# A change to a kernel

A Trainium2 kernel in raw Bass. Each change is traced through the code before it is run; then its result is given, and at the end why.

## The inputs

From the reference program:

~~~python
D_MODEL = 1024
BATCH = 1
SEQ = 128
DEPTH = 1
DEC_BATCH = 1
DEC_SEQ = 512
PAST_LEN = 128
GRID_W = 64
H_ATT = 8
HEAD_DIM = 64
D_ATT = H_ATT * HEAD_DIM
D_HYENA = 512
D_MIX = D_ATT + D_HYENA
D_IN = 3 * D_ATT + 3 * D_HYENA
NA_ROWS = 8
NA_COLS = 16
Q_BLOCK = 128
SHORT_CONV = 3
FILTER_BANDS = 16
EMB_DIM = 1 + 2 * FILTER_BANDS
FILTER_FF = 64
DECAY_TARGET = 1e-2
FAST_DECAY_PCT = 0.3
SLOW_DECAY_PCT = 1.5
MIN_DECAY = math.log(DECAY_TARGET) / SLOW_DECAY_PCT
MAX_DECAY = math.log(DECAY_TARGET) / FAST_DECAY_PCT
N_GROUPS = 4
EXPERTS_PER_GROUP = 4
N_EXPERTS = N_GROUPS * EXPERTS_PER_GROUP
TOP_K = 2
D_EXPERT = 512
N_MOD = 6
EPS = 1e-6
NEG_INF = -1e30
kernel_name = "hybrid_na_hyena_hmoe_diffusion_step"
f32 = jnp.float32
~~~

The reference program's inputs, by name, type and shape:

~~~text
x_prompt: float32 [1, 128, 1024]
x_sample: float32 [1, 512, 1024]
cache_k: float32 [1, 1, 128, 8, 64]
cache_v: float32 [1, 1, 128, 8, 64]
c: float32 [1, 1024]
c_ctx: float32 [1024]
w_ada: float32 [1, 1024, 6144]
b_ada: float32 [1, 6144]
norm1_g: float32 [1, 1024]
w_in: float32 [1, 1024, 3072]
rpb: float32 [1, 8, 15, 31]
conv_w: float32 [1, 3, 1536]
conv_b: float32 [1, 1536]
filt_w1: float32 [1, 33, 64]
filt_b1: float32 [1, 64]
filt_w2: float32 [1, 64, 64]
filt_b2: float32 [1, 64]
filt_w3: float32 [1, 64, 1024]
filt_freq: float32 [1, 64]
hyena_skip: float32 [1, 512]
gnorm_att: float32 [1, 512]
gnorm_hyena: float32 [1, 512]
w_out: float32 [1, 1024, 1024]
norm2_g: float32 [1, 1024]
router_grp_w: float32 [1, 1024, 4]
router_grp_b: float32 [1, 4]
router_exp_w: float32 [1, 1024, 16]
router_exp_b: float32 [1, 16]
w_gate: float32 [1, 16, 1024, 512]
w_up: float32 [1, 16, 1024, 512]
w_down: float32 [1, 16, 512, 1024]
final_g: float32 [1024]
~~~

## The kernel

This version passes the check below. Parts that the changes do not touch are left out, as marked.

~~~python
import math
from contextlib import ExitStack
import numpy as np
import concourse.bass as bass
from concourse import mybir
F32 = mybir.dt.float32
F16 = mybir.dt.float16
F32R = mybir.dt.float32r
I32 = mybir.dt.int32
U32 = mybir.dt.uint32
ALU = mybir.AluOpType
ACT = mybir.ActivationFunctionType
AX = mybir.AxisListType.X
P = 128
D = 1024
KT = D // P
LAT, CTX = 512, 128
TOK = LAT + CTX
NT = TOK // P
CT = NT - 1
H, DH = 8, 64
CH = 512
CB = CH // P
GRID_W, NA_ROWS, NA_COLS = 64, 8, 16
ROWS = LAT // GRID_W
FF, EMB = 64, 33
NG, EPG = 4, 4
NE = NG * EPG
FE = 512
EPS = 1e-6
TWO_PI = 2.0 * math.pi
ROUND = 1.5 * 2.0 ** 23
PI_A = float(np.float32(6.28125))
PI_B = float(np.float32(np.float32(1.9353071795e-3) * 1.0))
PI_B = float(np.floor(PI_B * 2 ** 22) / 2 ** 22)
PI_C = float(np.float32(TWO_PI - PI_A - PI_B))
CAP = 128
BASE = 2048
QW = 1024
HALVES = 2
WQ, WK, WV, WX0, WX1, WVH = range(6)
HY = [WVH, WX1, WX0]
ADA_GROUPS, ADA_PARTS = 3, 4
AW = 2048
QUAD = 32
def key_tiles(b):
    return [t for t in (b - 1, b, b + 1) if 0 <= t < CT] if b < CT else []
PAIRS = H // 2
def heads(v):
    return 2 * v, 2 * v + 1
STEPS = PAIRS * NT + 9
FILL = {2: [("wh", 0, 0)], 3: [("wh", 1, 0)], 4: [("wh", 2, 0)], 5: [("wh", 3, 0)], 6: [("wh", 0, 1)],
# ... lines 53 to 56 left out
ROUTE_BEHIND_VALUES = {PAIRS * NT: 2}
ROUTER_STEP = 9
SUMS = [f for v in range(STEPS) for f in FILL.get(v, ()) if f[0] != "h2"]
LATE_STEP = PAIRS * NT + 1
ADDED = {f: i + 1 for i, f in enumerate(SUMS)}
def fillers_out(v):
    if v == LATE_STEP:
        return []
    return (FILL[v - 1] if v == LATE_STEP + 1 else []) + FILL.get(v, [])
def stat_of(v):
    return v // PAIRS - 1 if v > PAIRS and v % PAIRS == 2 and v // PAIRS <= NT else None
def psum_jobs():
    jobs = []
    turn = [0, 0]
    def add(name, eng, bank=None):
        if bank is None:
            bank = turn[0] % 6
            turn[0] += 1
        jobs.append((name, bank, eng))
    def add_route(b):
        for g in range(2):
            add(("xrT", b, g), "act", 5 + turn[1] % 2)
            turn[1] += 1
        add(("rt", b), "dve", 7)
# ... lines 81 to 158 left out
JOBS = psum_jobs()
JOB = {name: i for i, (name, _, _) in enumerate(JOBS)}
ORD = {}
LATER = {("ast", NT - 1): ("wa", NT - 1, 0)}
# ... lines 163 to 167 left out
LOADS = [(("ada", 0, 0), 0), (("ada", 0, 1), 1), (("ada", 0, 2), 2), (("ada", 0, 3), 3), (("win", WVH), 0),
# ... lines 169 to 171 left out
CHUNKS = [c for c, _ in LOADS]
IN_SLOT = [s for _, s in LOADS]
NRING = 4
NCH = len(CHUNKS)
CHUNK = {c: i for i, c in enumerate(CHUNKS)}
ARRIVED = [16 * IN_SLOT[:i + 1].count(IN_SLOT[i]) for i in range(NCH)]
ESLOTS = 6
ESLOT = [1, 2, 0, 3, 4, 5]
PROJ = [(w, CHUNK[("win", w)]) for w in HY + [WQ, WK, WV]]
WIN_KB = [[167, 171, 140, 125], [182, 186, 190, 194], [167, 171, 140, 178],
          [188, 192, 167, 171], [178, 182, 188, 192], [0, 4, 8, 12]]
HYROW = range(3)
HALF = LAT // 2
FRONT = 3 * P
# ... lines 186 to 199 left out
LAST_JOB = last_jobs()
def program(nc, a, outs):
    ctx = ExitStack()
    with ctx:
        def sb(name, shape, dt=F32):
            return ctx.enter_context(nc.sbuf_tensor(name, shape, dt))
        def sem(name):
            return ctx.enter_context(nc.semaphore(name))
        bank = [ctx.enter_context(nc.psum_tensor(f"bank{i}", [P, 512], F32)) for i in range(8)]
        KB = 256
        def part(name, kb, shape, dt=F32R):
            if not kb:
                with nc.sbuf_tensor(name, shape, dt) as t:
                    return t
            with nc.sbuf_tensor(name + "_before", [P, int(kb * KB)], F32), nc.sbuf_tensor(name, shape, dt) as t:
                return t
# ... lines 216 to 219 left out
        WP = [[part(f"WP{c}{r}", kb, [P, QW]) for r, kb in enumerate(kbs)] for c, kbs in enumerate(WIN_KB)]
        WH = part("WH", 128, [P, HALVES, 4, QW])
        slot_kb = [0, 16, 32, 48, 164, 180]
        slot = [part(f"slot{i}", kb, [P, 4 * QW], F32)[:, :] for i, kb in enumerate(slot_kb)]
        WL = [part(f"WL{i}", kb, [P, 4, QW]) for i, kb in enumerate(slot_kb)]
        big = sb("big", [P, 198 * KB])
        def at(kb, *shape):
            n = int(np.prod(shape))
            v = big[:, int(kb * KB):int(kb * KB) + n]
            if len(shape) == 1:
                return v
            names = "abcd"[:len(shape)]
            return v.rearrange(f"p ({' '.join(names)}) -> p {' '.join(names)}",
                               **{x: s for x, s in zip(names[1:], shape[1:])})
# ... lines 234 to 245 left out
        UW = 644
# ... lines 247 to 251 left out
        SD = at(0, 2, 2, 2, CH)
# ... lines 253 to 259 left out
        V = at(114.25, NT, CH)
# ... lines 261 to 264 left out
        PT = at(8, 2, 4, P)
# ... lines 266 to 285 left out
        wdiag = at(84, NT - 1, 2, P)
        ident = sb("ident", [P, P])
        b_buf = [at(176, 512), at(186, 512), at(186, 512)]
        mrow = [at(134, 512), at(145, 512), at(145, 512)]
# ... lines 290 to 307 left out
        A = sb("assigned_to", [P, NT, NE], F16)
# ... lines 309 to 324 left out
        SETS = NG + 1
# ... lines 326 to 341 left out
        m_dram = nc.dram_tensor("m_scratch", [2, 6 * D], F32).ap()
        h2_dram = nc.dram_tensor("h2_scratch", [TOK, D], F32).ap()
        rs_dram = nc.dram_tensor("r_scratch", [2, NG + NE], F32).ap()
        y_dram = nc.dram_tensor("y_scratch", [2 * TOK, D], F32).ap()
# ... lines 346 to 360 left out
        act_chain, dve_chain, pool_chain = sem("act_chain"), sem("dve_chain"), sem("pool_chain")
# ... lines 362 to 408 left out
        f_cmb, f_rt, f_ok, f_out = sem("f_cmb"), sem("f_rt"), sem("f_ok"), sem("f_out")
        def full(eng, *name):
            eng.wait_ge(pe_full, JOB[name] + 1)
            return bank[JOBS[JOB[name]][1]]
        def have(eng, *name):
            eng.wait_ge(drained[JOBS[JOB[name]][2]], ORD[name])
        def drain(ins, *name):
            return ins.then_inc(drained[JOBS[JOB[name]][2]], 1)
        def wait_past(eng, sema, count):
            if not isinstance(count, int) or count > 0:
                eng.wait_ge(sema, count)
        def win_high(act, c, r):
            i = PROJ[c][1]
            act.wait_ge(chunk_in[IN_SLOT[i]], ARRIVED[i])
            act.copy(WP[c][r][:, :], slot[IN_SLOT[i]][:, r * QW:(r + 1) * QW]).then_inc(wp_high, 1)
        def win_low(dve, c, r):
            i = PROJ[c][1]
            dve.wait_ge(wp_high, 4 * c + r + 1)
            dve.tensor_tensor(WL[IN_SLOT[i]][:, r, :], slot[IN_SLOT[i]][:, r * QW:(r + 1) * QW],
                              WP[c][r][:, :].bitcast(F32), ALU.subtract).then_inc(wp_low, 1)
        def expert_steps(eng, p, step):
            for m in range(3):
                step(p, m // 2, m % 2, m)
            with eng.Fori(1, pairs - 2) as i:
                step(p, i, 1)
                step(p, i + 1, 0)
            for m in range(NE - 3, NE + 1):
                step(p, m // 2, m % 2, m)
        def quarter(s, w, r):
            return slot[ESLOT[3 * s + w]][:, r * QW:(r + 1) * QW]
        def high_half(w, s):
            return s if w == 0 else 1 - s
        def wait_pv(eng, u):
            if u % H == H - 1:
                full(eng, "o", u // H)
            else:
                eng.wait_ge(pv_ok, u // H * (H - 1) + u % H + 1)
        def turned_x(act, b, halves=range(2)):
            for g in halves:
                bk = full(act, "xrT", b, g)
                if b >= 1:
                    full(act, "rt", b - 1)
                drain(act.copy(xrT[:, 4 * g:4 * g + 4, :].rearrange("p a b -> p (a b)"), bk[:, :]), "xrT", b, g)
        def chunk_src(c):
            if c[0] == "tables":
                return a["dft"]
            if c[0] == "ada":
                return a["w_ada"][c[2] * 2 * P:(c[2] + 1) * 2 * P, c[1] * AW:(c[1] + 1) * AW].rearrange("(k p) n -> p k n", p=P)
            w = {"win": a["w_in"], "wout": a["w_out"]}[c[0]]
            return w[:, c[1] * 512:(c[1] + 1) * 512].rearrange("(k p) n -> p k n", p=P)
        def chunk_view(i):
            return slot[IN_SLOT[i]].rearrange("p (k n) -> p k n", n=AW if CHUNKS[i][0] == "ada" else 512)
# ... lines 461 to 463 left out
        def _(sp):
            sp.dma_start(net, a["net"]).then_inc(in_mlp, 16)
            sp.dma_start(mw3.rearrange("p a n -> p (a n)"), a["w3"]).then_inc(in_w3, 16)
            def load_chunk(i):
                before = [j for j in range(i) if IN_SLOT[j] == IN_SLOT[i]]
                if before:
                    c = CHUNKS[before[-1]]
                    if c[0] == "ada" and c[2] < ADA_PARTS - 1:
                        sp.wait_ge(ada_used, c[1] * (ADA_PARTS - 1) + c[2] + 1)
                    else:
                        full(sp, *LAST_JOB[before[-1]])
                src = chunk_src(CHUNKS[i])
                if len(src.shape) == 2:
                    src = src.rearrange("p (k n) -> p k n", n=512)
                sp.dma_start(chunk_view(i), src).then_inc(chunk_in[IN_SLOT[i]], 16)
            load_chunk(0)
            sp.dma_start(dec, a["dec"].rearrange("(t p) n -> p t n", p=P)).then_inc(in_dec, 16)
# ... lines 481 to 493 left out
            for c in range(2):
                for kind, row in enumerate((4, 3)):
                    sp.dma_start(mcol2[:, kind, :, c:c + 1],
                                 m_dram[c:c + 1, row * D:(row + 1) * D].rearrange("a (k p) -> p k a", p=P),
                                 allow_slow_non_contiguous=True).then_inc(mcol2_in, 16)
            have(sp, "rsh")
            sp.dma_start(rs_dram, rshift[:, :]).then_inc(rshift_out, 16)
# ... lines 501 to 505 left out
            def load_weights(j, e, s, ended=None):
                if ended is not None:
                    sp.wait_ge(used[j], ended * 4)
                w, n = (wg, wu, wd)[j], 512 if j < 2 else 1024
                src = w[bass.ds(e, 1), :, :] if not isinstance(e, int) else w[e:e + 1, :, :]
                src = src.rearrange("a (k p) n -> p (a k) n", p=P)
                sp.dma_start(slot[ESLOT[3 * s + j]].rearrange("p (k n) -> p k n", n=n), src)\
                  .then_inc(ew_in[3 * s + j], 16)
            def load_expert(e, s, ended):
                for j in range(3):
                    load_weights(j, e, s, ended)
# ... lines 517 to 527 left out
            def ahead(e, s):
                for j in range(2):
                    load_weights(j, e, s, e - 1)
# ... lines 531 to 557 left out
        def _(pool):
            n_chain = [0]
            def link(ins):
                n_chain[0] += 1
                ins.then_inc(pool_chain, 1)
                pool.wait_ge(pool_chain, n_chain[0])
            pool.memset(scond[:, :, :], 0.0).then_inc(scond_ok, 1)
            link(pool.memset(ident[:, :], 0.0))
            link(pool.affine_select(out=ident[:, :], in_=ident[:, :], compare_op=ALU.not_equal, fill=1.0,
                                    base=0, pattern=[[-1, P]], channel_multiplier=1))
            link(pool.memset(ones[:, :], 1.0))
# ... lines 569 to 585 left out
            def rows_of(dst, c, v, s_in):
                pool.dma_start(dst, m_dram[c:c + 1, v * D:(v + 1) * D].rearrange("a n -> (a n)")
                               .partition_broadcast(P)).then_inc(s_in, 16)
            def bias(u):
# ... lines 590 to 594 left out
                for j, t in enumerate(kts):
                    dt = t - b + 1
                    out = Tm[:, u % 3, P * (1 + j):P * (2 + j)].rearrange("p (r c) -> p r c", c=NA_COLS)
                    in1 = base[:, h, :, dt * NA_COLS:(dt + 1) * NA_COLS]
                    in0 = maskb[:, kind, dt * NA_COLS:(dt + 1) * NA_COLS].unsqueeze(1)\
                        .broadcast_to([P, NA_ROWS, NA_COLS])
                    last = pool.tensor_tensor(out, in0, in1, ALU.subtract)
                last.then_inc(tm_ok, 1)
            def add_up(f):
                _, b, n = f
                if ADDED[f] == 1:
                    pool.wait_ge(in_x, 16)
                have(pool, *f)
                cols = slice(n * 512, (n + 1) * 512)
                pool.tensor_tensor(x[:, b, cols], x[:, b, cols], wtmp[:, (ADDED[f] - 1) % 2, :], ALU.add).then_inc(wt2_ok, 1)
            def store_h2(b):
                pool.wait_ge(h2_ok, 2 * b + 2)
                pool.dma_start(h2_dram[b * P:(b + 1) * P, :], h2[:, b % 2, :]).then_inc(h2_out[b % 2], 16)
# ... lines 613 to 635 left out
            def gather(n, s):
                pool.wait_ge(idx_ok, n + 1)
                wait_past(pool, xgT_full, n * 2 - 2)
                pool.sem_inc(gather_go, 1)
                pool.indirect_dma_start(out=xg[:, s, :], out_offset=None, in_=h2_dram,
                                        in_offset=bass.IndirectOffsetOnAxis(ap=idx[:, s, 0:1].bitcast(U32), axis=0),
                                        bounds_check=TOK - 1, oob_is_err=False)\
                    .then_inc(xg_in[s], 16)
            def scatter(n, s):
                pool.wait_ge(sidx_ok, n + 1)
                pool.wait_ge(y_cpA, n + 1)
                pool.wait_ge(y_cpD, n + 1)
                pool.sem_inc(gather_go, 1)
                pool.indirect_dma_start(out=y_dram, out_offset=bass.IndirectOffsetOnAxis(ap=sidx[:, s:s + 1].bitcast(U32), axis=0),
                                        in_=yout[:, s, :], in_offset=None, bounds_check=2 * TOK - 1,
                                        oob_is_err=False).then_inc(y_out[s], 16)
            def load_tail():
                for c in range(2):
                    pool.dma_start(gt2[:, c, :], m_dram[c:c + 1, 5 * D:6 * D].rearrange("a n -> (a n)")
                                   .partition_broadcast(P)).then_inc(tail_in, 16)
                pool.dma_start(fg, a["fg"].partition_broadcast(P)).then_inc(tail_in, 16)
            def one_pass(p, then=None):
                for s in range(2):
                    gather(p * NE + s, s)
                if then is not None:
                    then()
                expert_steps(pool, p, step)
                for s in range(2):
                    pool.wait_ge(y_out[s], (p + 1) * (pairs * 16))
            def step(p, i, s, m=None):
                n = (i + p * pairs) * 2 + s
                if m is None or m + 2 < NE:
                    gather(n + 2, s)
                if m != 0:
                    scatter(n - 1, 1 - s)
# ... lines 671 to 678 left out
        def _(act):
            n_chain = [0]
            def link(ins):
                n_chain[0] += 1
                ins.then_inc(act_chain, 1)
                act.wait_ge(act_chain, n_chain[0])
# ... lines 685 to 689 left out
            def load_bias(g):
                act.dma_start(b_buf[g], a["b_ada"][g]).then_inc(b_in[g], 16)
# ... lines 692 to 741 left out
            def conv_input(c, cb):
                b = full(act, "hy", c, cb)
                if c == 0 and cb == 0:
                    act.wait_ge(strip_ok, 3)
                if c > 0:
                    act.wait_ge(conv_ok, (c - 1) * CB + cb + 1)
                dst = ustrip[:, cb, 1:1 + LAT].rearrange("p (r b c) -> p b r c", r=ROWS, c=NA_COLS)
                drain(act.copy(dst[:, 0:CT - 1], b[:, 0:FRONT].rearrange("p (b r c) -> p b r c", r=ROWS, c=NA_COLS)), "hy", c, cb)
                if c == 1:
                    full(act, "hyp", 0, 1)
                if c < 2 or cb < 2:
                    win_high(act, c + 1, cb)
# ... lines 754 to 784 left out
            def store_rows(g):
                for q in range(4):
                    n = (4 * g + q) * 512
                    act.dma_start(m_dram[:, n:n + 512], mrow[g][q * QUAD:q * QUAD + 2, :]).then_inc(m_out[g - 1], 16)
# ... lines 789 to 791 left out
            def hyena_gain():
                act.wait_ge(hyo_ok, CB)
                for cb in range(CB):
                    act.activation(sq[:, cb, :], hyoT[:, cb, :], ACT.Square).then_inc(hsq_ok, 1)
                act.wait_ge(hsq_ok, CB)
                for cb in range(CB):
                    act.activation(hyoT[:, cb, :], hyoT[:, cb, :], ACT.Copy, scale=chn[:, 1, cb:cb + 1]).then_inc(hg_ok, 1)
# ... lines 799 to 830 left out
            def exps(u):
                b, h = u // H, u % H
                n = P * (1 + len(key_tiles(b)))
                have(act, "s", u)
                if u >= 4:
                    full(act, "pt", u - 4)
                act.activation(pr[:, u % 4, 0:n], sc[:, u % 4, 0:n], ACT.Exp, bias=nmx[:, u % 4:u % 4 + 1], scale=-1.0,
                               accum_out=rsum[:, u % 4:u % 4 + 1]).then_inc(p_ok, 1)
            def probs_turned(u):
                nk = 1 + len(key_tiles(u // H))
                b = full(act, "pt", u)
                if u >= 2:
                    wait_pv(act, u - 2)
                drain(act.copy(PT[:, u % 2, 0:nk, :].rearrange("p a b -> p (a b)"), b[:, 0:nk * P]), "pt", u)
            def att_squares(b):
                have(act, "o", b)
                act.activation(osq, oraw[:, b % 2], ACT.Square).then_inc(osq_ok, 1)
            def x1_square(b):
                act.wait_ge(wt2_ok, ADDED[("wa", b, 1)])
                act.activation(sq_out, x[:, b, :], ACT.Square, scale=1.0 / 32.0,
                               accum_out=ss[:, 0, b:b + 1]).then_inc(x1_sq, 1)
            def last_x1_square(half, dst, done):
                act.wait_ge(x1_ok, half + 1)
                act.activation(sq_out[:, half * 512:(half + 1) * 512], x[:, NT - 1, half * 512:(half + 1) * 512], ACT.Square,
                               scale=1.0 / 32.0, accum_out=dst).then_inc(done, 1)
# ... lines 856 to 891 left out
            def rest_of_routing():
                act.wait_ge(route_e, 1)
                act.activation(g_exp, g_arg, ACT.Exp).then_inc(route_a, 1)
                act.wait_ge(route_e, 2)
                act.activation(e_exp, e_arg, ACT.Exp).then_inc(route_a, 1)
                act.wait_ge(h2_out[0], 16 * 3)
                act.wait_ge(h2_out[1], 16 * 2)
            def high_parts(w, n, s, freed, count, quarters=range(4)):
                act.wait_ge(ew_in[3 * s + w], (n - s) * 8 + 16)
                for r in quarters:
                    if freed is not None:
                        wait_past(act, freed, count + (r + 1))
                    act.copy(WH[:, high_half(w, s), r, :], quarter(s, w, r)).then_inc(high_ok[w], 1)
            def rows_high(n):
                for g in range(2):
                    act.wait_ge(xgT_full, n * 2 + (g + 1))
                    act.copy(xgTh[:, 4 * g:4 * g + 4, :].rearrange("p a b -> p (a b)"), bank[g][:, :]).then_inc(xh_ok, 1)
            def step(p, i, s, m=None):
                n = (i + p * pairs) * 2 + s
# ... lines 911 to 916 left out
                if m != NE:
                    act.wait_ge(used[0], n * 4 + 4)
                    wait_past(act, hid_ok, n)
                    act.activation(sil, bank[2][:, :], ACT.Silu).then_inc(sil_ok, 1)
                if m != 0:
                    act.wait_ge(hidT_full, n)
                    act.copy(hidTh[:, :, :].rearrange("p a b -> p (a b)"), bank[4][:, :]).then_inc(hh_ok, 1)
                    if m != NE:
                        high_parts(2, n - 1, 1 - s, used[0], n * 4)
# ... lines 926 to 932 left out
                if m != 0:
                    act.wait_ge(used[2], n * 4)
                    wait_past(act, y_out[1 - s], (n - 1 - (1 - s)) * 8)
                    act.copy(yout[:, 1 - s, 0:512], bank[5][:, :]).then_inc(y_cpA, 1)
            full(act, "rt", NT - 1)
            def one_pass(p, then=None):
                wait_past(act, used[2], p * (NE * 4))
                high_parts(0, p * NE, 0, None, 0)
                if then is not None:
                    then()
                rows_high(p * NE)
                act.wait_ge(route_ok, 1)
                expert_steps(act, p, step)
# ... lines 946 to 950 left out
            for t in range(1, NT):
                for k in range(2):
                    act.activation(wdiag[:, t - 1, k, :], ident[:, :], ACT.Copy,
                                   scale=wts[:, k, t:t + 1]).then_inc(wdiag_ok, 1)
            for t in range(NT + 1):
# ... lines 956 to 964 left out
        def _(dve):
            n_chain = [0]
            def link(ins):
                n_chain[0] += 1
                ins.then_inc(dve_chain, 1)
                dve.wait_ge(dve_chain, n_chain[0])
# ... lines 971 to 1015 left out
            def fold(job, kt, odd, dst):
                for ri in range(2):
                    b = full(dve, job, kt, ri, 0)
                    have(dve, job, kt, ri, 1)
                    dve.tensor_tensor(dst[:, 0, ri, :], b[:, :], odd[:, kt, ri, :], ALU.add)
                    drain(dve.tensor_tensor(dst[:, 1, ri, :], b[:, :], odd[:, kt, ri, :], ALU.subtract), job, kt, ri, 0)
# ... lines 1022 to 1030 left out
            dve.scalar_tensor_tensor(out=mcol[:, 0], in0=mraw, scalar=1.0,
                                     in1=g1c[:, :].unsqueeze(2).broadcast_to([P, KT, 2]),
                                     op0=ALU.add, op1=ALU.mult).then_inc(mcol_ok, 1)
            dve.wait_ge(mcol_ok, 1)
            fold("kf", 1, kodd, K[:, 1])
            def input_low(k):
                dve.wait_ge(hTh_ok, k + 1)
                part = (slice(None), k, slice(0, LAT)) if k < KT else (slice(None), slice(None), slice(LAT, TOK))
                dve.tensor_tensor(hTl[part], hT[part], hTh[part].bitcast(F32), ALU.subtract).then_inc(hTl_ok, 1)
# ... lines 1040 to 1137 left out
            def scores(u):
                b = full(dve, "s", u)
                n = P * (1 + len(key_tiles(u // H)))
                if u >= 4:
                    dve.wait_ge(p_ok, u - 3)
                if u < CT * H:
                    dve.wait_ge(tm_ok, u + 1)
                else:
                    dve.wait_ge(tm_ok, CT * H)
                drain(dve.tensor_tensor_reduce(sc[:, u % 4, 0:n], b[:, 0:n], Tm[:, u % 3, 0:n], 1.0, 3.0e38,
                                               ALU.add, ALU.min, nmx[:, u % 4:u % 4 + 1]), "s", u)
            def normed(u):
                n = P * (1 + len(key_tiles(u // H)))
                c = slice(u % 4, u % 4 + 1)
                dve.wait_ge(p_ok, u + 1)
                link(dve.reciprocal(rinv[:, c], rsum[:, c]))
                dve.tensor_scalar(pr[:, u % 4, 0:n], pr[:, u % 4, 0:n], rinv[:, c], None, ALU.mult).then_inc(pn_ok, 1)
            def out_tile(b):
                bk = full(dve, "o", b)
                if b >= 2:
                    dve.wait_ge(osq_ok, b - 1)
                r = oraw[:, b % 2]
                drain(dve.tensor_copy(r.rearrange("p a n -> p (a n)"), bk[:, :]), "o", b)
                if b == 0:
                    dve.wait_ge(kv_out, 32)
                have(dve, "o", b)
                dve.tensor_tensor(attT[:, :, b * P:(b + 1) * P], r, chn[:, 2, :].unsqueeze(2).broadcast_to([P, CB, P]),
                                  ALU.mult).then_inc(att_ok, 1)
            def out_sums(b):
                dve.wait_ge(osq_ok, b + 1)
                if b >= 2:
                    full(dve, "ast", b - 2)
                link(dve.tensor_tensor(osq[:, 0:2, :], osq[:, 0:2, :], osq[:, 2:4, :], ALU.add))
                dve.tensor_tensor(osum[:, b % 2, :], osq[:, 0, :], osq[:, 1, :], ALU.add).then_inc(osum_ok, 1)
            def stat(b):
                bk = full(dve, "ast", b)
                drain(dve.tensor_copy(ss[:, 3, b:b + 1], bk[:, b:b + 1]), "ast", b)
            def scaled_rows(b):
                if b >= 2:
                    dve.wait_ge(h2_out[b % 2], 16 * (b // 2))
                link(dve.tensor_tensor(h2[:, b % 2, :], x[:, b, :], G2[:, b // CT, :], ALU.mult))
            def root_taken(b):
                dve.wait_ge(n_rt, b + 1)
                link(dve.reciprocal(ss[:, 2, b:b + 1], ss[:, 1, b:b + 1]))
            def shifted_half(b, g):
                cols = slice(g * 512, (g + 1) * 512)
                dve.scalar_tensor_tensor(out=h2[:, b % 2, cols], in0=h2[:, b % 2, cols], scalar=ss[:, 2, b:b + 1],
                                         in1=SH2[b // CT][:, cols], op0=ALU.mult, op1=ALU.add).then_inc(h2_ok, 1)
            def modulated(b):
                dve.wait_ge(wt2_ok, ADDED[("wa", b, 1)])
                scaled_rows(b)
                root_taken(b)
                for g in range(2):
                    shifted_half(b, g)
            def modulated_router():
                dve.wait_ge(mcol2_in, 64)
                for c in range(2):
                    dve.tensor_tensor(rwm[:, c], rw[:, :, :], mcol2[:, 0, :, c:c + 1].broadcast_to([P, KT, NG + NE]),
                                      ALU.mult).then_inc(rwm_ok, 1)
                bk = full(dve, "rsh")
                drain(dve.tensor_copy(rshift[:, :], bk[0:2, 0:NG + NE]), "rsh")
            def shifted_bias():
                dve.wait_ge(rshift_in, 32)
                link(dve.tensor_tensor(rbm[:, :, :], rbm[:, :, :], rb[:, :].unsqueeze(1).broadcast_to([P, 2, NG + NE]), ALU.add))
            def logits(b):
                bk = full(dve, "rt", b)
                drain(dve.scalar_tensor_tensor(out=lg[:, b, :], in0=bk[:, 0:NG + NE], scalar=ss[:, 2, b:b + 1],
                                               in1=rbm[:, b // CT, :], op0=ALU.mult, op1=ALU.add), "rt", b)
# ... lines 1206 to 1270 left out
            def first_max(val, mx, out):
                link(dve.tensor_reduce(mx, val, AX, ALU.max))
                link(dve.tensor_tensor(out, val, mx.broadcast_to([P, NT * SETS, NG]), ALU.is_equal))
                link(dve.scalar_tensor_tensor(out=keys, in0=out, scalar=-float(NG),
                                              in1=iota[:, 0:NG].unsqueeze(1).broadcast_to([P, NT * SETS, NG]),
                                              op0=ALU.mult, op1=ALU.add))
                link(dve.tensor_reduce(low, keys, AX, ALU.min))
                link(dve.tensor_tensor(out, keys, low.broadcast_to([P, NT * SETS, NG]), ALU.is_equal))
            flat1, flat2 = (v.rearrange("p t g j -> p (t g) j") for v in (first_of, second_of))
            first_max(lsets, max1, flat1)
# ... lines 1281 to 1283 left out
            experts1, experts2 = first_of[:, :, 1:SETS, :], second_of[:, :, 1:SETS, :]
            in_group = first_of[:, :, 0, :].unsqueeze(3).broadcast_to([P, NT, NG, EPG])
            def by_group(v):
                return v.rearrange("p t (g j) -> p t g j", j=EPG)
# ... lines 1288 to 1290 left out
            link(dve.scalar_tensor_tensor(out=dest[:, :, :], in0=A2, scalar=float(TOK),
                                          in1=tid[:, :].unsqueeze(2).broadcast_to([P, NT, NE]), op0=ALU.mult, op1=ALU.add))
            bk = full(dve, "rank")
            drain(dve.scalar_tensor_tensor(out=rankm[:, :, :], in0=bk[:, 0:NT * NE].rearrange("p (t e) -> p t e", e=NE),
                                           scalar=1.0, in1=A[:, :, :], op0=ALU.add, op1=ALU.mult), "rank")
            have(dve, "rank")
            def slots_of(n, e, s):
                wait_past(dve, idx_full, n - 1)
                dve.tensor_copy(pair[:, s, :, 1:2], dest[:, :, bass.ds(e, 1)]).then_inc(dest_ok, 1)
                dve.tensor_tensor(sel[:, s], iota[:, 1:P + 1].unsqueeze(1).broadcast_to([P, NT, P]),
                                  rankm[:, :, bass.ds(e, 1)].broadcast_to([P, NT, P]), ALU.is_equal).then_inc(sel_ok, 1)
            def numbers(n, s):
                dve.wait_ge(idx_full, n + 1)
                wait_past(dve, xg_in[s], (n - s) * 8)
                dve.tensor_scalar(idx[:, s, :], bank[7][:, 0:2], float(BASE), None, ALU.add).then_inc(idx_ok, 1)
            def keep_rows(n, s):
                dve.wait_ge(idx_ok, n + 1)
                wait_past(dve, y_out[s], (n - s) * 8)
                dve.tensor_copy(sidx[:, s:s + 1], idx[:, s, 1:2]).then_inc(sidx_ok, 1)
            def rows_low(n):
                for g in range(2):
                    dve.wait_ge(xh_ok, n * 2 + (g + 1))
                    part = slice(4 * g, 4 * g + 4)
                    dve.tensor_tensor(xgTl[:, part, :].rearrange("p a b -> p (a b)"), bank[g][:, :],
                                      xgTh[:, part, :].rearrange("p a b -> p (a b)").bitcast(F32), ALU.subtract)\
                       .then_inc(xl_ok, 1)
            def low_parts(w, n, s, quarters=range(4)):
                for r in quarters:
                    dve.wait_ge(high_ok[w], n * 4 + (r + 1))
                    dve.tensor_tensor(WL[ESLOT[3 * s + w]][:, r, :], quarter(s, w, r),
                                      WH[:, high_half(w, s), r, :].bitcast(F32), ALU.subtract).then_inc(low_ok[w], 1)
            def step(p, i, s, m=None):
# ... lines 1323 to 1330 left out
                if m != 0:
                    dve.wait_ge(hh_ok, n)
                    dve.tensor_tensor(hidTl[:, :, :].rearrange("p a b -> p (a b)"), bank[4][:, :],
                                      hidTh[:, :, :].rearrange("p a b -> p (a b)").bitcast(F32), ALU.subtract)\
                       .then_inc(hl_ok, 1)
                    if m != NE:
                        low_parts(2, n - 1, 1 - s)
                if m != NE:
                    dve.wait_ge(used[1], n * 4 + 4)
                    dve.wait_ge(sil_ok, n + 1)
                    wait_past(dve, hidT_full, n)
                    dve.tensor_tensor(hid, sil, bank[3][:, :], ALU.mult).then_inc(hid_ok, 1)
                following = m is None or m + 1 < NE
                if following:
# ... lines 1345 to 1356 left out
                if m != 0:
                    dve.wait_ge(used[2], n * 4)
                    wait_past(dve, y_out[1 - s], (n - 1 - (1 - s)) * 8)
                    dve.tensor_copy(yout[:, 1 - s, 512:1024], bank[6][:, :]).then_inc(y_cpD, 1)
            def rest_of_routing():
                top = max1.rearrange("p (t g) o -> p t (g o)", g=SETS)
                dve.tensor_tensor(g_arg, lg[:, :, 0:NG], top[:, :, 0:1].broadcast_to([P, NT, NG]), ALU.subtract)\
                   .then_inc(route_e, 1)
                link(dve.tensor_tensor(e_diff, max2.rearrange("p (t g) o -> p t (g o)", g=SETS), top, ALU.subtract))
# ... lines 1366 to 1372 left out
                link(dve.reciprocal(e_inv, e_inv))
                w1 = wts[:, 0, :].unsqueeze(2)
                link(dve.tensor_tensor(w1, e_inv, g_sum, ALU.mult))
                link(dve.tensor_tensor(wts[:, 1, :].unsqueeze(2), w1, e_exp, ALU.mult))
                bk = full(dve, "total")
                drain(dve.tensor_reduce(most, bk[:, 0:NE], AX, ALU.max), "total")
# ... lines 1379 to 1381 left out
            def one_pass(p, then=None):
                for s in range(2):
                    slots_of(p * NE + s, s, s)
                for s in range(2):
                    numbers(p * NE + s, s)
                if then is not None:
                    then()
                else:
                    low_parts(0, p * NE, 0)
                rows_low(p * NE)
                expert_steps(dve, p, step)
# ... lines 1393 to 1400 left out
            for t in range(NT + 1):
# ... lines 1402 to 1409 left out
                elif t < NT:
                    for h in range(2):
                        half = slice(h * 512, (h + 1) * 512)
                        dve.wait_ge(f_sum, 2 * (t - 1) + h + 1)
                        dve.tensor_tensor(yab[:, t, 0, half], bank[2 * (t - 1) + h][:, :], gt2[:, t // CT, half],
                                          ALU.mult).then_inc(f_mul, 1)
                    dve.wait_ge(f_mul, 2 * t)
# ... lines 1417 to 1424 left out
        def _(pe):
            def open_bank(*name):
                j = JOB[name]
                prev = [q for q in range(j) if JOBS[q][1] == JOBS[j][1]]
                if prev:
                    have(pe, *JOBS[prev[-1]][0])
                return bank[JOBS[j][1]]
            def close(ins):
                ins.then_inc(pe_full, 1)
            def group(out, terms, start=True):
                for i, (l, r) in enumerate(terms):
                    ins = pe.matmul(out, l, r, start=(i == 0), stop=(i == len(terms) - 1))
                return ins
            def chunk(c):
                i = CHUNK[c]
                pe.wait_ge(chunk_in[IN_SLOT[i]], ARRIVED[i])
                return slot[IN_SLOT[i]]
            def turn(out, src):
                return pe.transpose(out, src, ident[:, :])
            pe.wait_ge(consts_ok, 2)
            def ada(g, part):
                W = chunk(("ada", g, part)).rearrange("p (k n) -> p k n", n=AW)
                b = open_bank("ada", g) if part == 0 else bank[7]
                for k in range(2):
                    for q in range(4):
                        rows = slice(q * QUAD, (q + 1) * QUAD)
                        ins = pe.matmul(b[rows, :], scond[:, 2 * part + k, :], W[:, k, q * 512:(q + 1) * 512],
                                        start=part + k == 0, stop=part == ADA_PARTS - 1 and k == 1)
                if part == ADA_PARTS - 1:
                    close(ins)
                else:
                    ins.then_inc(ada_used, 1)
            pe.wait_ge(in_mlp, 16)
            for layer in range(2):
                src, k, w, n = (zf, EMB, w12[0:EMB, 0, :], FF) if layer == 0 else (mh[0], FF, w12[:, 1:3, :], P)
                w = w if layer == 0 else w.rearrange("p a b -> p (a b)")
                if layer:
                    pe.wait_ge(sin_ok, 1)
                for i, (lo, hi) in enumerate(((0, LAT), (LAT, TOK))):
                    b = open_bank(f"mlp{layer + 1}", i)
                    close(pe.matmul(b[0:n, 0:hi - lo], w, src[0:k, lo:hi], start=True, stop=True))
                if layer == 0:
                    pe.wait_ge(in_ctx, 16)
# ... lines 1468 to 1475 left out
            for t in range(NT):
                for d in range(2):
                    b = open_bank("filt", t, d)
                    close(pe.matmul(b[:, :], mh[1][:, t * P:(t + 1) * P], mw3[:, d, :], start=True, stop=True))
                if t == 1:
                    ada(0, 1)
            def context(jobp, tile_p):
                for ri in range(2):
                    b = open_bank(jobp, ri)
                    close(pe.matmul(b[:, :], dftp[:, ri, :], tile_p[ri], start=True, stop=True))
            def spectrum(job, kt, F, tiles, parities=(1, 0)):
                for par in parities:
                    for ri in range(2):
                        b = open_bank(job, kt, ri, par)
                        close(group(b[:, :], [(F[:, par, ri, t, kt * P:(kt + 1) * P], tiles[ri][:, 2 * par + t, :])
                                              for t in range(2)]))
# ... lines 1492 to 1517 left out
            def products(out, l, r, first, last):
                for i, (u, v) in enumerate(((0, 0), (0, 1), (1, 0))):
                    ins = pe.matmul(out, l[u], r[v], start=first and i == 0, stop=last and i == 2)
                return ins
            def split_group(out, terms, c=None):
                for k, (l, r) in enumerate(terms):
                    if c is not None and k % 2 == 0:
                        pe.wait_ge(wp_low, 4 * c + k // 2 + 1)
                    ins = products(out, l, r, k == 0, k == len(terms) - 1)
                return ins
            def win_parts(c, k, lo, hi):
                cols = slice(k % 2 * 512 + lo, k % 2 * 512 + hi)
                return WP[c][k // 2][:, cols], WL[IN_SLOT[PROJ[c][1]]][:, k // 2, cols]
            def input_parts(k, lo, hi):
                return hTh[:, k, lo:hi], hTl[:, k, lo:hi]
            def project(job, jobp, c):
                rest = TOK - FRONT
                for cb in range(CB):
                    weights = [win_parts(c, k, cb * P, (cb + 1) * P) for k in range(KT)]
                    b = open_bank(*job, cb)
                    close(split_group(b[:, 0:FRONT], [(weights[k], input_parts(k, 0, FRONT)) for k in range(KT)],
                                      c if cb == 0 else None))
                    bp = open_bank(*jobp, cb // 2)
                    ins = split_group(bp[:, cb % 2 * rest:(cb % 2 + 1) * rest],
                                      [(weights[k], input_parts(k, FRONT, TOK)) for k in range(KT)])
                    if cb % 2:
                        close(ins)
# ... lines 1545 to 1579 left out
            F = chunk(("tables",)).rearrange("p (d a b t k) -> p d a b t k", d=2, a=2, b=2, k=HALF)
# ... lines 1581 to 1603 left out
            for t in range(NT):
                ins = pe.matmul(b[:, t:t + 1], sq[:, 0, t * P:(t + 1) * P], ones[:, 0:1], start=True, stop=True)
            close(ins)
            for t in range(NT):
# ... lines 1608 to 1619 left out
            def scores(v):
                b, pair = v // PAIRS, v % PAIRS
                kts = key_tiles(b)
                for u in heads(v):
                    hp = u % 2 * DH
                    bk = open_bank("s", u)
                    kc = ckT[hp:hp + DH, pair, :] if b < CT else KTt[hp:hp + DH, pair, LAT:TOK]
                    ins = pe.matmul(bk[:, 0:P], QT[hp:hp + DH, pair, b * P:(b + 1) * P], kc, start=True, stop=True)
                    if not kts:
                        close(ins)
                if kts:
                    for u in heads(v):
                        hp = u % 2 * DH
                        bk = bank[JOBS[JOB[("s", u)]][1]]
                        close(pe.matmul(bk[:, P:P * (1 + len(kts))], QT[hp:hp + DH, pair, b * P:(b + 1) * P],
                                        KTt[hp:hp + DH, pair, kts[0] * P:(kts[-1] + 1) * P], start=True, stop=True))
            def turn_probs(u):
                bk = open_bank("pt", u)
                pe.wait_ge(pn_ok, u + 1)
                for j in range(1 + len(key_tiles(u // H))):
                    ins = turn(bk[:, j * P:(j + 1) * P], pr[:, u % 4, j * P:(j + 1) * P])
                close(ins)
            def values(v):
# ... lines 1643 to 1647 left out
                for j in range(1 + len(kts)):
                    for u in heads(v):
# ... lines 1650 to 1652 left out
                        w = V[:, kts[j - 1], cols] if j else cv[:, cols] if b < CT else V[:, CT, cols]
                        ins = pe.matmul(bank[4][hp:hp + DH, pair * P:(pair + 1) * P], w, PT[:, u % 2, j, :],
                                        start=j == 0, stop=j == len(kts))
                        if j == len(kts):
# ... lines 1657 to 1660 left out
            def att_stat(b):
                bk = open_bank("ast", b)
                pe.wait_ge(osum_ok, b + 1)
                close(pe.matmul(bk[:, b:b + 1], osum[:, b % 2, :], ones[:, 0:1], start=True, stop=True))
            def route(b):
                for g in range(2):
                    if b < NT - 1:
                        pe.wait_ge(wt2_ok, ADDED[("wa", b, g)])
                    else:
                        pe.wait_ge(x1_ok, g + 1)
                    bk = open_bank("xrT", b, g)
                    for j in range(4):
                        ins = turn(bk[:, j * P:(j + 1) * P], x[:, b, (4 * g + j) * P:(4 * g + j + 1) * P])
                    close(ins)
                pe.wait_ge(rwm_ok, 2)
                bk = open_bank("rt", b)
                for g in range(2):
                    have(pe, "xrT", b, g)
                    for k in range(4 * g, 4 * g + 4):
                        ins = pe.matmul(bk[:, 0:NG + NE], xrT[:, k, :], rwm[:, b // CT, k, :], start=k == 0, stop=k == KT - 1)
                close(ins)
            def router_shift():
                pe.wait_ge(mcol2_in, 64)
                bk = open_bank("rsh")
                close(group(bk[0:2, 0:NG + NE], [(mcol2[:, 1, k, :], rw[:, k, :]) for k in range(KT)]))
            def mixed(f):
                kind, b, n = f
                W = chunk(("wout", n)).rearrange("p (k n) -> p k n", n=512)
                src, k0 = (attT, 0) if kind == "wa" else (hyoT, CB)
                if kind == "wa":
                    pe.wait_ge(att_ok, b + 1)
                bk = open_bank(*f)
                close(group(bk[:, :], [(src[:, cb, b * P:(b + 1) * P], W[:, k0 + cb, :]) for cb in range(CB)]))
            pe.wait_ge(hg_ok, CB)
            pe.wait_ge(in_small, 80)
            for v in range(-1, STEPS):
                if v + 1 < PAIRS * NT:
                    scores(v + 1)
                if stat_of(v) is not None:
                    att_stat(stat_of(v))
                if v == ROUTER_STEP:
                    router_shift()
                for f in FILL.get(v, ()):
                    if f[0] == "h2":
                        route(f[1])
                    else:
                        mixed(f)
                if 1 <= v <= PAIRS * NT:
                    values(v - 1)
                if v in ROUTE_BEHIND_VALUES:
                    route(ROUTE_BEHIND_VALUES[v])
                if 0 <= v < PAIRS * NT:
                    for u in heads(v):
                        turn_probs(u)
            pe.wait_ge(assigned, 1)
            bk = open_bank("rank")
            pe.matmul(bk[:, 0:NT * NE], tri[:, :], A[:, :, :].rearrange("p t e -> p (t e)"), start=True, stop=False)
            for q in range(NT - 1):
                ins = pe.matmul(bk[:, (q + 1) * NE:NT * NE], ones16[:, :],
                                A[:, q, :].unsqueeze(1).broadcast_to([P, NT - 1 - q, NE]), start=False, stop=q == NT - 2)
            close(ins)
            have(pe, "rank")
            def numbers(n, s):
                pe.wait_ge(dest_ok, n + 1)
                pe.wait_ge(sel_ok, n + 1)
                wait_past(pe, idx_ok, n)
                group(bank[7][:, 0:2], [(sel[:, s, t, :], pair[:, s, t, :]) for t in range(NT)]).then_inc(idx_full, 1)
            def turn_rows(n, s):
                pe.wait_ge(xg_in[s], (n - s) * 8 + 16)
                wait_past(pe, xl_ok, n * 2)
                for g in range(2):
                    for j in range(4):
                        ins = turn(bank[g][:, j * P:(j + 1) * P], xg[:, s, (4 * g + j) * P:(4 * g + j + 1) * P])
                    ins.then_inc(xgT_full, 1)
            def step(p, i, s, m=None):
                n = (i + p * pairs) * 2 + s
                if m != NE:
                    pe.wait_ge(xl_ok, n * 2 + 2)
                for w, freed in ((0, sil_ok), (1, hid_ok)):
                    if m == NE:
                        break
                    wait_past(pe, freed, n)
                    for r in range(4):
                        pe.wait_ge(low_ok[w], n * 4 + (r + 1))
                        for k in range(2):
                            cols = slice(k * FE, (k + 1) * FE)
                            ins = products(bank[2 + w][:, :], (xgTh[:, 2 * r + k, :], xgTl[:, 2 * r + k, :]),
                                           (WH[:, high_half(w, s), r, cols], WL[ESLOT[3 * s + w]][:, r, cols]),
                                           r == 0 and k == 0, r == 3 and k == 1)
                        ins.then_inc(used[w], 1)
                    if w == 0 and m != 0:
                        turn_hidden(n)
                if m == NE:
                    turn_hidden(n)
                if m is None or m + 2 < NE:
                    numbers(n + 2, s)
                if m is None or m + 1 < NE:
                    turn_rows(n + 1, 1 - s)
                if m != 0:
                    pe.wait_ge(hl_ok, n)
                    wait_past(pe, y_cpA, n - 1)
                    wait_past(pe, y_cpD, n - 1)
                    for f in range(FE // P):
                        pe.wait_ge(low_ok[2], (n - 1) * 4 + (f + 1))
                        for half in range(2):
                            cols = slice(half * 512, (half + 1) * 512)
                            ins = products(bank[5 + half][:, :], (hidTh[:, f, :], hidTl[:, f, :]),
                                           (WH[:, high_half(2, 1 - s), f, cols], WL[ESLOT[3 * (1 - s) + 2]][:, f, cols]),
                                           f == 0, f == 3)
                        ins.then_inc(used[2], 1)
            def turn_hidden(n):
                pe.wait_ge(hid_ok, n)
                wait_past(pe, hl_ok, n - 1)
                for f in range(FE // P):
                    ins = turn(bank[4][:, f * P:(f + 1) * P], hid[:, f * P:(f + 1) * P])
                ins.then_inc(hidT_full, 1)
            def one_pass(p):
                for s in range(2):
                    numbers(p * NE + s, s)
                if isinstance(p, int):
                    bk = open_bank("total")
                    close(group(bk[:, 0:NE], [(ones16[:, :], A[:, t, :]) for t in range(NT)]))
                turn_rows(p * NE, 0)
                have(pe, "total")
                expert_steps(pe, p, step)
            one_pass(0)
            pe.wait_ge(route_ok, 1)
            v = pe.value_load(over[0:1, 0:1])
            with pe.If(v > 0):
                with pe.Fori(1, NT) as p:
                    one_pass(p)
            pe.wait_ge(wdiag_ok, 2 * (NT - 1))
            for t in range(1, NT):
                for k in range(2):
                    pe.wait_ge(yab_in[t][k], 16)
                    for h in range(2):
                        ins = pe.matmul(bank[2 * (t - 1) + h][:, :], wdiag[:, t - 1, k, :],
                                        yab[:, t, k, h * 512:(h + 1) * 512], start=(k == 0), stop=(k == 1))
                        if k == 1:
                            ins.then_inc(f_sum, 1)
def constants():
    f = np.float32
    feats, decs = [], []
    lo, hi = math.log(1e-2) / 1.5, math.log(1e-2) / 0.3
    deltas = np.abs(np.linspace(lo, hi, CH))
    fb = np.linspace(1e-4, 15, 16)[:, None]
    for L in (LAT, CTX):
        t = np.linspace(0.0, 1.0, L)[None, :]
        w = 2.0 * np.pi * np.arange(L)[None, :] / L
        if L == LAT:
            order = np.r_[0:L:2, 1:L:2]
            t, w = t[:, order], w[:, order]
        feats.append(np.concatenate([t, np.cos(fb * w), -np.sin(fb * w)], axis=0))
        decs.append(np.exp(-t.T * deltas[None, :]))
    def transforms(L):
        n, k = np.arange(L)[:, None], np.arange(L)[None, :]
        th = np.pi * ((2 * k + 1) * n % (4 * L)) / (2 * L) * 1.0
        th = 2 * np.pi * ((2 * k + 1) * n % (4 * L)) / (4 * L)
        return np.cos(th), -np.sin(th)
    def parities(m):
        return np.stack([m[0::2], m[1::2]], 0)
    forward, inverse = [], []
    for m in transforms(LAT):
        m = m[:, :LAT // 2]
        forward.append(parities(m).reshape(2, 2, P, LAT // 2).transpose(2, 0, 1, 3))
        inverse.append(parities(m / LAT).reshape(2, LAT // 2, 2, P).transpose(3, 0, 2, 1))
    dft = np.concatenate([np.stack(forward, 2).reshape(P, -1), np.stack(inverse, 2).reshape(P, -1)], 1)
    c, s = transforms(CTX)
    dftp = np.stack([c, s, c.T / CTX, s.T / CTX], 1)
    maskb = np.full((P, 3, 3 * NA_COLS), 1e30)
    for kind, b in enumerate((0, 1, LAT // P - 1)):
        for p in range(P):
            qc = b * NA_COLS + p % NA_COLS
            cs = min(max(qc - NA_COLS // 2, 0), GRID_W - NA_COLS)
            kc = (b - 1) * NA_COLS + np.arange(3 * NA_COLS)
            maskb[p, kind, (kc >= cs) & (kc < cs + NA_COLS)] = 0.0
    return {
        "zf": np.concatenate(feats, 1).astype(f), "dec": np.concatenate(decs, 0).astype(f),
        "dft": dft.astype(f), "dftp": dftp.astype(f), "maskb": maskb.astype(f),
        "iota": np.tile(np.arange(P + 1, dtype=np.float16), (P, 1)),
        "tid": (np.arange(NT)[None, :] * P + np.arange(P)[:, None] - BASE).astype(np.float16),
    }
def kernel(**inp):
    import concourse.bacc as bacc
    from concourse.bass_utils import run_bass_kernel_spmd
    g = {k: np.asarray(v) for k, v in inp.items()}
    def cols(v):
        return v.reshape(-1, P).T
    def quads(v):
        out = np.zeros((v.shape[0], P, 512), np.float32)
        for q in range(v.shape[1]):
            out[:, q * QUAD:q * QUAD + 2, :] = v[:, q, None, :]
        return out
# ... lines 1854 to 1861 left out
    net[0:FF, TOK + FF:TOK + 3 * FF] = np.tile(g["filt_w2"][0], (1, 2))
    net[:, TOK + 3 * FF:TOK + 3 * FF + 3] = np.tile(np.stack([g["filt_b1"][0], g["filt_b2"][0], g["filt_freq"][0]], 1), (2, 1))
    arrays = {
# ... lines 1865 to 1872 left out
        "net": net, "w3": np.tile(np.concatenate([g["filt_w3"][0][:, :CH], g["filt_w3"][0][:, CH:]], 0), (1, 2)),
# ... lines 1874 to 1880 left out
    for name, v in arrays.items():
        v = np.ascontiguousarray(v)
        sent["in_" + name] = v
        a[name] = nc.dram_tensor("in_" + name, v.shape, mybir.dt.from_np(v.dtype), kind="ExternalInput").ap()
    shapes = {"y": (TOK, D), "k": (CTX, CH), "v": (CTX, CH)}
    outs = {n: nc.dram_tensor("out_" + n, s, F32, kind="ExternalOutput").ap() for n, s in shapes.items()}
# ... lines 1887 to 1893 left out
~~~

## The check

Each version is built for the chip and then run in the instruction-level simulator with its race detector on. The run must end, and the outputs must be finite and agree with the reference within bounds. A version can fail by a data race, a semaphore race, a deadlock, NaN or inf, wrong values, a read of memory that it has not written, or a refusal by the build. The simulator fills memory that was never written with NaN and refuses most reads of bytes that still belong to an earlier tile. The race detector takes semaphore waits and drains, with what follows from them, as order. Queue order serves between TensorE's matmuls and transposes, except in the row-tile case below; on another engine it does not order a compute instruction's write after an earlier compute instruction's read, whatever the distance. It also counts as data races, when nothing orders them, two engines on one PSUM bank and 32-partition quadrant, reads included; two matmuls from different row tiles of one tiling mode into one bank and quadrant; and two Pool instructions in which different Q7 cores both read or both write the same 16 partitions, the cores being counted from each operand's start partition. A wait on an engine's compute instruction covers its earlier compute instructions. Most reads of SBUF or PSUM bytes last written under another tensor's name are refused, padding included.

## Change 1, to the kernel above

~~~diff
--- before.py
+++ after.py
@@ -1725,6 +1725,9 @@
                 pe.wait_ge(sel_ok, n + 1)
                 wait_past(pe, idx_ok, n)
                 group(bank[7][:, 0:2], [(sel[:, s, t, :], pair[:, s, t, :]) for t in range(NT)]).then_inc(idx_full, 1)
+            def keep_busy(count):
+                for i in range(count):
+                    pe.matmul(bank[2][:, :], ident[:, :], ident[:, :].unsqueeze(1).broadcast_to([P, 4, P]), start=True, stop=True)
             def turn_rows(n, s):
                 pe.wait_ge(xg_in[s], (n - s) * 8 + 16)
                 wait_past(pe, xl_ok, n * 2)
@@ -1780,6 +1783,8 @@
                 if isinstance(p, int):
                     bk = open_bank("total")
                     close(group(bk[:, 0:NE], [(ones16[:, :], A[:, t, :]) for t in range(NT)]))
+                if isinstance(p, int):
+                    keep_busy(3)
                 turn_rows(p * NE, 0)
                 have(pe, "total")
                 expert_steps(pe, p, step)
@@ -1789,6 +1794,7 @@
             with pe.If(v > 0):
                 with pe.Fori(1, NT) as p:
                     one_pass(p)
+            keep_busy(7)
             pe.wait_ge(wdiag_ok, 2 * (NT - 1))
             for t in range(1, NT):
                 for k in range(2):
~~~

### Trace

1. The diff, hunk by hunk.
 - Hunk 1 defines `keep_busy(count)`: `count` matmuls into `bank[2][:, :]`, stationary `ident[:, :]`, moving `ident` broadcast to `[P, 4, P]`, start and stop both true, no wait, no increment.
 - Hunk 2 calls `keep_busy(3)` in PE's `one_pass` when `p` is an int, after the "total" group and before `turn_rows(p * NE, 0)`.
 - Hunk 3 calls `keep_busy(7)` after the `pe.If` block and before `pe.wait_ge(wdiag_ok, 2 * (NT - 1))`.

2. Operand legality. `ident` is `sb("ident", [P, P])`, F32, 128 columns. The moving view is 128 x 4 x 128 = 512 columns, one 2 KiB bank in fp32. Both operands are F32 in SBUF, and the output is a whole bank from partition 0. A broadcast moving operand with a zero step is already used for `A[:, q, :].unsqueeze(1).broadcast_to(...)`. `ident` is written by Pool before `consts_ok`, and PE waits on `consts_ok` at its start; transposes have read it since. Legal and written.

3. Hunk 2, who else uses bank 2 at that time? Before the experts, bank 2 belongs to the JOBS list: a job added without a bank takes `bank = turn[0] % 6`, so banks 0 to 5 rotate over such jobs. The last user of bank 2 is drained by DVE, ACT or whichever engine is listed. Is that drain known to PE at `keep_busy(3)`?
 PE passed `pe.wait_ge(assigned, 1)`, `open_bank("rank")`, `have(pe, "rank")`, then `numbers(0, 0)` with waits on `dest_ok` and `sel_ok`, all DVE. DVE signals these after it has processed every `lg`, including "rt" of block NT-1. That last "rt" rests on PE's `route(4)`, which waits `x1_ok` of 2, meaning x1 of the last block is complete. LATER maps `("ast", 4)` to `("wa", 4, 0)`; likely every "wa" was drained before that x1.

4. Could a bank 2 drain by ACT or Pool still be pending? GpSimd cannot reach PSUM, so drains are on ACT or DVE; `add_up` reads `wtmp` after `have(pool, *f)`. ACT drains "pt" in order; its last, u = 39, precedes PE's values(19), whose "o" 4 DVE drains before att_ok 5, needed by "wa" 4. ACT's copies of "xrT" use banks 5 and 6, and PE waits `have(pe, "xrT", b, g)`; a wait on ACT's drained count covers ACT's earlier instructions. The final such wait comes at `route(4)`, late in the ACT list. DVE's `sel_ok` covers all earlier DVE reads. So bank 2 is quiet before the experts on the printed lines.

5. Next user after hunk 2. The first expert step has PE write `bank[2]` with `start` true at r == 0, k == 0, in queue order on PE. Both are full 128-row matmuls, one row tile, so PE order suffices. ACT's read waits `used[0] >= 4`, after PE's last product. The `keep_busy` results are overwritten, since first_mm clears bits and overwrites. Bank 7 and the idx group are untouched. With `p` a Fori register the call is skipped.

6. Hunk 3, where does bank 2 stand? The last expert step computing into bank 2 is m = NE - 1 = 15, read by ACT's Silu, which increments `sil_ok`. PE's m = 16 step runs `turn_hidden(16)`: `pe.wait_ge(hid_ok, 16)`. DVE increments `hid_ok` after `dve.wait_ge(sil_ok, n + 1)` = 16. So the Silu read of bank 2 is ordered before PE's step 16, hence before `keep_busy(7)`. In the conditional passes the same counts hold with p·NE added.

7. Final stage readers of bank 2. The combine writes `bank[2 * (t - 1) + h]`: t = 1 gives banks 0 and 1, t = 2 gives banks 2 and 3, t = 4 gives 6 and 7. DVE's printed read of bank 2 waits `f_sum >= 2 * (t - 1) + h + 1` = 3, which follows PE's k = 1 matmul for bank 2. That matmul follows `keep_busy(7)` in the PE queue, with `start=(k == 0)` overwriting. Does anything else touch bank 2 between? Tile t = 0 appears in left-out lines; t = 0 has no PE matmul, so no bank holds its result.

8. SBUF side: is `ident` overwritten or overlapped later? It is its own `sb` tensor, not an `at(...)` view. ACT reads it for `wdiag` at the end, a read beside a read. Semaphores: none added, so `pe_full` and `used` counts stay. `JOBS` order is unchanged, since `keep_busy` opens no job.

9. A wait on PE after `keep_busy(3)`: `turn_rows` waits `xg_in[0] >= 16`, fed by gather, independent of the `keep_busy` matmuls. No cycle is added.

10. Weighing. The riskiest access is `keep_busy(3)` on bank 2 without `open_bank`; it closes through the `sel_ok`, `dest_ok` and `xrT` waits. `keep_busy(7)` closes through `hid_ok` 16 after `sil_ok` 16. Left-out job lines leave a small residue. Forecast: it passes.

Verdict before the run: it passes the check (chance of passing: 92 in 100).

### Result

The version passed the check. It also gave the right result on a Trainium2 chip.

## Why change 1 passed

A near version failed with a data race:

~~~text
RaceCondition: Single-core race (core 0)
WRITE(big) without proper synchronization with prior op READ(big) which is PE instruction #3272, but this WRITE is only synchronized with PE instructions through #3265.
Prior Instruction I-9249 :  PE Matmult out=[dt.float32@bank2_set:[[512, 128], [1, 512]]] in=[dt.float32@big_set+16384:[[50688, 128], [1, 512]], dt.float32@ident_set:[[128, 128], [1, 128]]] start_tensor_calc=True stop_tensor_calc=True tile_size=(128, 128) tile_position=(0, 0) 
[cut]
~~~

From that version to this one:

~~~diff
--- before.py
+++ after.py
@@ -1726,7 +1726,7 @@
                 wait_past(pe, idx_ok, n)
                 group(bank[7][:, 0:2], [(sel[:, s, t, :], pair[:, s, t, :]) for t in range(NT)]).then_inc(idx_full, 1)
-            def keep_busy(count, src):
+            def keep_busy(count):
                 for i in range(count):
-                    pe.matmul(bank[2][:, :], ident[:, :], src, start=True, stop=True)
+                    pe.matmul(bank[2][:, :], ident[:, :], ident[:, :].unsqueeze(1).broadcast_to([P, 4, P]), start=True, stop=True)
             def turn_rows(n, s):
                 pe.wait_ge(xg_in[s], (n - s) * 8 + 16)
@@ -1785,5 +1785,5 @@
                     close(group(bk[:, 0:NE], [(ones16[:, :], A[:, t, :]) for t in range(NT)]))
                 if isinstance(p, int):
-                    keep_busy(3, x[:, 0, 0:512])
+                    keep_busy(3)
                 turn_rows(p * NE, 0)
                 have(pe, "total")
@@ -1795,5 +1795,5 @@
                 with pe.Fori(1, NT) as p:
                     one_pass(p)
-            keep_busy(7, x[:, 0, 0:512])
+            keep_busy(7)
             pe.wait_ge(wdiag_ok, 2 * (NT - 1))
             for t in range(1, NT):
~~~

The added matmuls signal nothing, so no later writer can be ordered behind their reads by a semaphore of their own. What keeps this right is the moving operand `ident[:, :].unsqueeze(1).broadcast_to([P, 4, P])`. `ident` is a separate tensor, `sb("ident", [P, P])`, which Pool fills at the start, and no printed line writes it again.

The near version streamed `x[:, 0, 0:512]`, which lies in `big`. Its message names a PE matmul into `bank2_set` that reads `big_set+16384`, and a later write to `big` ordered only behind PE instruction #3265, while the read is #3272. The gap of 7 equals `keep_busy(7)`, so the read is likely the last of those seven. The writer is not named; it is likely in the closing stage, whose block t = 0 needs no PE matmul and so need not wait for `f_sum`. The rule comes from the message: a write needs an ordering wait behind an earlier read on another engine.

The output side holds too. `turn_hidden(16)` waits for `hid_ok` 16, which DVE raises after `sil_ok` 16, so the last Silu read of bank 2 is over. The real sums then overwrite the bank with `start=(k == 0)`, and DVE reads it only at `f_sum` 3.

The trace in hindsight. The forecast was right. Step 8 decided the operand side: `ident` "is its own `sb` tensor, not an `at(...)` view". Steps 6 and 7 decided the late output in bank 2; their counts, 16 for `hid_ok` and 3 for `f_sum`, recount correctly. Step 3 rested on a guess about `LATER`, whose use is left out, and steps 3 and 4 on the left-out bank list and ACT order. The pass settles those doubts about bank 2 before the experts for the simulator, and the correct result on the chip agrees. Step 10 ranked bank 2 as the riskiest and did not mention the unsignalled read of the moving operand, which is where the near version broke.

To carry over. When filler matmuls that increment nothing are added, check both the bank they write and who later writes the bytes they read; a constant that is never rewritten needs no completion signal, while for a reused buffer the later writer must be ordered behind the reads, for example by a wait on a later PE matmul's increment.
